# Expert phase: gathered-row transposes widened to full 128-row tiles, with the unused rows of the third tile set to zero

A Trainium2 kernel in raw Bass, reviewed for correctness before it was run.

## The reference

~~~python
import jax, jax.numpy as jnp
from jax import lax
import numpy as np
D_MODEL = 1024
BATCH = 1
SEQ = 512
DEPTH = 1
DEC_BATCH = 1
DEC_SEQ = 2048
PAST_LEN = 128
N_Q_HEADS = 8
N_KV_HEADS = 2
HEAD_DIM = 64
WINDOW = 128
ATTN_BLOCK = 128
GLA_HEADS = 4
GLA_HEAD_K = 64
GLA_HEAD_V = 128
GLA_GATE_RANK = 16
GLA_GATE_NORMALIZER = 16.0
GLA_CHUNK = 16
N_EXPERTS = 16
EXPERT_HIDDEN = 1024
CAPACITY_FACTOR = 2
NORM_EPS = 1e-6
ATTN_Q_WIDTH = N_Q_HEADS * HEAD_DIM
ATTN_KV_WIDTH = N_KV_HEADS * HEAD_DIM
GLA_KEY_WIDTH = GLA_HEADS * GLA_HEAD_K
GLA_VAL_WIDTH = GLA_HEADS * GLA_HEAD_V
IN_SPLITS = (ATTN_Q_WIDTH, ATTN_KV_WIDTH, ATTN_KV_WIDTH, GLA_KEY_WIDTH, GLA_KEY_WIDTH,
             GLA_VAL_WIDTH, GLA_VAL_WIDTH, GLA_GATE_RANK, GLA_GATE_RANK, D_MODEL, D_MODEL)
IN_WIDTH = (ATTN_Q_WIDTH + 2 * ATTN_KV_WIDTH + 2 * GLA_KEY_WIDTH + 2 * GLA_VAL_WIDTH
            + 2 * GLA_GATE_RANK + 2 * D_MODEL)
kernel_name = 'hybrid_swa_gla_ec_encoder'
def rms_norm(x, w):
    xf = x.astype(jnp.float32)
    y = xf * lax.rsqrt(jnp.mean(xf * xf, axis=-1, keepdims=True) + NORM_EPS)
    return (y * w.astype(jnp.float32)).astype(x.dtype)
def split_cols(t):
    out, start = [], 0
    for w in IN_SPLITS:
        out.append(t[..., start:start + w])
        start += w
    return out
def alibi_slopes(n):
    return jnp.asarray([2.0 ** (-8.0 * (h + 1) / n) for h in range(n)], dtype=jnp.float32)
def windowed_gqa(q, k, v, sink):
    B, S = q.shape[0], q.shape[1]
    L = ATTN_BLOCK
    nb = S // L
    G = N_Q_HEADS // N_KV_HEADS
    qb = q.reshape(B, nb, L, N_KV_HEADS, G, HEAD_DIM)
    def band(t):
        tp = jnp.pad(t, ((0, 0), (L, L), (0, 0), (0, 0))).reshape(B, nb + 2, L, N_KV_HEADS, HEAD_DIM)
        return jnp.concatenate([tp[:, :-2], tp[:, 1:-1], tp[:, 2:]], axis=2)
    kw, vw = band(k), band(v)
    s = jnp.einsum('bnqhgd,bnkhd->bnhgqk', qb, kw).astype(jnp.float32) * (HEAD_DIM ** -0.5)
    dist = jnp.arange(L)[:, None] - jnp.arange(3 * L)[None, :] + L
    kpos = jnp.arange(nb)[:, None] * L + jnp.arange(3 * L)[None, :] - L
    valid = (jnp.abs(dist)[None] <= WINDOW) & ((kpos >= 0) & (kpos < S))[:, None, :]
    slopes = alibi_slopes(N_Q_HEADS).reshape(N_KV_HEADS, G)
    s = s - slopes[:, :, None, None] * jnp.abs(dist).astype(jnp.float32)
    s = jnp.where(valid[None, :, None, None], s, -jnp.inf)
    sk = sink.astype(jnp.float32).reshape(N_KV_HEADS, G)[:, :, None]
    m = jnp.maximum(s.max(-1), sk)
    p = jnp.exp(s - m[..., None])
    denom = p.sum(-1) + jnp.exp(sk - m)
    o = jnp.einsum('bnhgqk,bnkhd->bnqhgd', (p / denom[..., None]).astype(v.dtype), vw)
    return o.reshape(B, S, ATTN_Q_WIDTH)
def gla_chunked(q, k, v, log_a, strict):
    B, S, H, K = q.shape
    V = v.shape[-1]
    C = GLA_CHUNK
    n = S // C
    q = q.reshape(B, n, C, H, K)
    k = k.reshape(B, n, C, H, K)
    b = jnp.cumsum(log_a.reshape(B, n, C, H, K), axis=2)
    v = v.reshape(B, n, C, H, V)
    t_idx = jnp.arange(C)
    mask = (t_idx[:, None] > t_idx[None, :]) if strict else (t_idx[:, None] >= t_idx[None, :])
    diff = b[:, :, :, None] - b[:, :, None, :]
    decay = jnp.exp(jnp.where(mask[:, :, None, None], diff, -jnp.inf))
    A = jnp.einsum('bnthk,bnshk,bntshk->bnhts', q, k, decay)
    o_intra = jnp.einsum('bnhts,bnshv->bnthv', A, v)
    b_last = b[:, :, -1]
    kv = jnp.einsum('bnchk,bnchv->bnhkv', k * jnp.exp(b_last[:, :, None] - b), v)
    def step(state, inp):
        dec, upd = inp
        return dec[..., None] * state + upd, state
    _, s_prev = lax.scan(step, jnp.zeros((B, H, K, V), jnp.float32),
                         (jnp.exp(b_last).transpose(1, 0, 2, 3), kv.transpose(1, 0, 2, 3, 4)))
    s_prev = s_prev.transpose(1, 0, 2, 3, 4)
    o_inter = jnp.einsum('bnchk,bnhkv->bnchv', q * jnp.exp(b), s_prev)
    return (o_intra + o_inter).reshape(B, S, H, V)
def token_mixer(h, p, l):
    B, S, _ = h.shape
    f32 = jnp.float32
    (aq, ak, av, gq, gk, gv, gr, glf, glb, ga, gg) = split_cols(h @ p['w_in'][l])
    attn = windowed_gqa(aq.reshape(B, S, N_Q_HEADS, HEAD_DIM), ak.reshape(B, S, N_KV_HEADS, HEAD_DIM),
                        av.reshape(B, S, N_KV_HEADS, HEAD_DIM), p['attn_sink'][l])
    gq = gq.reshape(B, S, GLA_HEADS, GLA_HEAD_K).astype(f32) * (GLA_HEAD_K ** -0.5)
    gk = gk.reshape(B, S, GLA_HEADS, GLA_HEAD_K).astype(f32)
    gv = gv.reshape(B, S, GLA_HEADS, GLA_HEAD_V).astype(f32)
    la_f = jax.nn.log_sigmoid((glf @ p['gla_wa2_fwd'][l] + p['gla_ba_fwd'][l]).astype(f32)) / GLA_GATE_NORMALIZER
    la_b = jax.nn.log_sigmoid((glb @ p['gla_wa2_bwd'][l] + p['gla_ba_bwd'][l]).astype(f32)) / GLA_GATE_NORMALIZER
    la_f = la_f.reshape(B, S, GLA_HEADS, GLA_HEAD_K)
    la_b = la_b.reshape(B, S, GLA_HEADS, GLA_HEAD_K)
    o_f = gla_chunked(gq, gk, gv, la_f, False)
    o_b = gla_chunked(gq[:, ::-1], gk[:, ::-1], gv[:, ::-1], la_b[:, ::-1], True)[:, ::-1]
    o_g = rms_norm(o_f + o_b, p['gla_norm'][l]).astype(h.dtype).reshape(B, S, GLA_VAL_WIDTH) * jax.nn.silu(gr)
    merged = (jax.nn.sigmoid(ga) * (attn @ p['w_branch_attn'][l])
              + jax.nn.sigmoid(gg) * (o_g @ p['w_branch_gla'][l]))
    return merged @ p['w_out'][l]
def expert_choice_ffn(h, w_router, w_gate, w_up, w_down):
    B, S, D = h.shape
    T = B * S
    cap = CAPACITY_FACTOR * T // N_EXPERTS
    xf = h.reshape(T, D)
    aff = jax.nn.softmax((xf @ w_router).astype(jnp.float32), axis=-1)
    g, idx = lax.top_k(aff.T, cap)
    xs = xf[idx]
    hid = jax.nn.silu(jnp.einsum('ecd,edf->ecf', xs, w_gate)) * jnp.einsum('ecd,edf->ecf', xs, w_up)
    ys = jnp.einsum('ecf,efd->ecd', hid, w_down) * g[..., None].astype(h.dtype)
    out = jnp.zeros((T, D), h.dtype).at[idx.reshape(-1)].add(ys.reshape(-1, D))
    return out.reshape(B, S, D)
def encoder_layer(x, c, p, l):
    ada = jax.nn.silu(c) @ p['w_ada'][l] + p['b_ada'][l]
    sh1, sc1, gt1, sh2, sc2, gt2 = jnp.split(ada[:, None, :], 6, axis=-1)
    h = rms_norm(x, p['norm_pre_mix'][l]) * (1 + sc1) + sh1
    x = x + gt1 * rms_norm(token_mixer(h, p, l), p['norm_post_mix'][l])
    h = rms_norm(x, p['norm_pre_ffn'][l]) * (1 + sc2) + sh2
    y = expert_choice_ffn(h, p['w_router'][l], p['w_gate_e'][l], p['w_up_e'][l], p['w_down_e'][l])
    return x + gt2 * rms_norm(y, p['norm_post_ffn'][l])
def setup_inputs(seed: int = 0) -> dict:
    key = jax.random.key(seed)
    ks = jax.random.split(key, 26)
    nrm = jax.random.normal
    D = D_MODEL
    return {
        'x_prompt': nrm(ks[0], (BATCH, SEQ, D), jnp.float32),
        'x_sample': nrm(ks[1], (DEC_BATCH, DEC_SEQ, D), jnp.float32),
        'c_prompt': nrm(ks[2], (BATCH, D), jnp.float32),
        'c_sample': nrm(ks[3], (DEC_BATCH, D), jnp.float32),
        'w_ada': nrm(ks[4], (DEPTH, D, 6 * D), jnp.float32) * (0.5 * D ** -0.5),
        'b_ada': nrm(ks[5], (DEPTH, 6 * D), jnp.float32) * 0.02,
        'norm_pre_mix': 1.0 + 0.05 * nrm(ks[6], (DEPTH, D), jnp.float32),
        'norm_post_mix': 1.0 + 0.05 * nrm(ks[7], (DEPTH, D), jnp.float32),
        'w_in': nrm(ks[8], (DEPTH, D, IN_WIDTH), jnp.float32) * D ** -0.5,
        'attn_sink': nrm(ks[9], (DEPTH, N_Q_HEADS), jnp.float32) * 0.5,
        'gla_wa2_fwd': nrm(ks[10], (DEPTH, GLA_GATE_RANK, GLA_KEY_WIDTH), jnp.float32) * GLA_GATE_RANK ** -0.5,
        'gla_ba_fwd': nrm(ks[11], (DEPTH, GLA_KEY_WIDTH), jnp.float32) * 0.1,
        'gla_wa2_bwd': nrm(ks[12], (DEPTH, GLA_GATE_RANK, GLA_KEY_WIDTH), jnp.float32) * GLA_GATE_RANK ** -0.5,
        'gla_ba_bwd': nrm(ks[13], (DEPTH, GLA_KEY_WIDTH), jnp.float32) * 0.1,
        'gla_norm': 1.0 + 0.05 * nrm(ks[14], (DEPTH, GLA_HEAD_V), jnp.float32),
        'w_branch_attn': nrm(ks[15], (DEPTH, ATTN_Q_WIDTH, D), jnp.float32) * ATTN_Q_WIDTH ** -0.5,
        'w_branch_gla': nrm(ks[16], (DEPTH, GLA_VAL_WIDTH, D), jnp.float32) * GLA_VAL_WIDTH ** -0.5,
        'w_out': nrm(ks[17], (DEPTH, D, D), jnp.float32) * D ** -0.5,
        'norm_pre_ffn': 1.0 + 0.05 * nrm(ks[18], (DEPTH, D), jnp.float32),
        'norm_post_ffn': 1.0 + 0.05 * nrm(ks[19], (DEPTH, D), jnp.float32),
        'w_router': nrm(ks[20], (DEPTH, D, N_EXPERTS), jnp.float32) * D ** -0.5,
        'w_gate_e': nrm(ks[21], (DEPTH, N_EXPERTS, D, EXPERT_HIDDEN), jnp.float32) * D ** -0.5,
        'w_up_e': nrm(ks[22], (DEPTH, N_EXPERTS, D, EXPERT_HIDDEN), jnp.float32) * D ** -0.5,
        'w_down_e': nrm(ks[23], (DEPTH, N_EXPERTS, EXPERT_HIDDEN, D), jnp.float32) * EXPERT_HIDDEN ** -0.5,
    }
def reference(x_prompt, x_sample, c_prompt, c_sample, w_ada, b_ada, norm_pre_mix, norm_post_mix, w_in,
              attn_sink, gla_wa2_fwd, gla_ba_fwd, gla_wa2_bwd, gla_ba_bwd, gla_norm, w_branch_attn,
              w_branch_gla, w_out, norm_pre_ffn, norm_post_ffn, w_router, w_gate_e, w_up_e, w_down_e):
    p = dict(w_ada=w_ada, b_ada=b_ada, norm_pre_mix=norm_pre_mix, norm_post_mix=norm_post_mix, w_in=w_in,
             attn_sink=attn_sink, gla_wa2_fwd=gla_wa2_fwd, gla_ba_fwd=gla_ba_fwd, gla_wa2_bwd=gla_wa2_bwd,
             gla_ba_bwd=gla_ba_bwd, gla_norm=gla_norm, w_branch_attn=w_branch_attn, w_branch_gla=w_branch_gla,
             w_out=w_out, norm_pre_ffn=norm_pre_ffn, norm_post_ffn=norm_post_ffn, w_router=w_router,
             w_gate_e=w_gate_e, w_up_e=w_up_e, w_down_e=w_down_e)
    y_prompt = x_prompt
    for l in range(DEPTH):
        y_prompt = encoder_layer(y_prompt, c_prompt, p, l)
    y_sample = x_sample
    for l in range(DEPTH):
        y_sample = encoder_layer(y_sample, c_sample, p, l)
    return (y_prompt, y_sample)
_drawn_inputs = setup_inputs
def setup_inputs(seed=0):
    import zlib
    import numpy as np
    out = dict(_drawn_inputs(seed))
    spreads = {}
    factors = {'attn_sink': 2.794, 'norm_post_ffn': 3.988}
    for name, (base, spread) in spreads.items():
        noise = np.random.default_rng([zlib.crc32(name.encode()), seed]).standard_normal(out[name].shape)
        drawn = base * np.exp(spread * noise) if base else spread * noise
        out[name] = __import__('jax').numpy.asarray(drawn.astype(out[name].dtype))
    for name, factor in factors.items():
        out[name] = (out[name] * factor).astype(out[name].dtype)
    return out
~~~

## The kernel before

This version passed the check below.

Parts that the change does not touch are left out, as marked.

~~~python
from contextlib import ExitStack
import concourse.bass as bass
from concourse import mybir
from concourse.alu_op_type import AluOpType as ALU
ACT = mybir.ActivationFunctionType
AX = mybir.AxisListType.X
F32 = mybir.dt.float32
F32R = mybir.dt.float32r
BF16 = mybir.dt.bfloat16
I32 = mybir.dt.int32
U32 = mybir.dt.uint32
P = 128
D = 1024
KD = D // P
N_PROMPT, N_SAMPLE = 512, 2048
T = N_PROMPT + N_SAMPLE
BLK = 512
NB = T // BLK
TPB = BLK // P
NT = T // P
EPS = 1e-6
N_Q_HEADS, HEAD_DIM = 8, 64
ATTN_Q, ATTN_KV = 512, 128
GLA_K, GLA_V, RANK = 256, 512, 16
C_AQ, C_AK, C_AV = 0, 512, 640
C_GQ, C_GK, C_GV, C_GR = 768, 1024, 1280, 1792
C_GL, C_GA, C_GG = 2304, 2336, 3360
N_EXP, HID = 16, 1024
CAP_P, CAP_S = 2 * N_PROMPT // N_EXP, 2 * N_SAMPLE // N_EXP
CAP = CAP_P + CAP_S
WCH = 2048
# ... lines 32 to 47 left out
class Mem:
# ... lines 49 to 54 left out
    def sb(self, name, shape, dt=F32):
        return self.stack.enter_context(self.nc.sbuf_tensor(f"{self.name}_{name}", shape, dt))
    def ps(self, name, shape, dt=F32):
        return self.stack.enter_context(self.nc.psum_tensor(f"{self.name}_{name}", shape, dt))
    def sem(self, name):
        self.sems.append(self.stack.enter_context(self.nc.semaphore(f"{self.name}_{name}")))
# ... lines 61 to 71 left out
def constants(nc, K):
    K.ident = K.sb("ident", [P, P])
    K.a1 = K.sb("a1", [P, NB, KD])
    K.b1 = K.sb("b1", [P, NB, KD])
# ... lines 76 to 86 left out
def phase_front(nc, K, I, S):
    CW, NCH = 256, 2 * D // 256
    with Mem(nc, "front") as M:
# ... lines 90 to 110 left out
        with nc.Block() as block:
# ... lines 112 to 128 left out
            def _(pool):
                pool.memset(K.ident[:], 0.0).then_inc(s_id, 1)
                pool.memset(K.neghalf[:], -0.5)
                pool.memset(cS[:], 0.0)
                pool.memset(eye[:], 0.0).then_inc(s_id, 1)
                pool.wait_ge(s_id, 2)
                pool.affine_select(out=K.ident[:], in_=K.ident[:], compare_op=ALU.not_equal, fill=1.0,
                                   base=0, pattern=[[-1, P]], channel_multiplier=1).then_inc(s_id, 1)
                pool.affine_select(out=eye[:], in_=eye[:], compare_op=ALU.not_equal, fill=1.0,
# ... lines 138 to 164 left out
            def _(pe):
# ... lines 166 to 177 left out
                def turn(k):
# ... lines 179 to 182 left out
                    for t in range(TPB):
                        ins = pe.transpose(bank[k][:, t * P:(t + 1) * P], x[:, t, k * P:(k + 1) * P], K.ident[:])
                    ins.then_inc(s_t, 1)
                pe.wait_ge(s_silu, 1)
# ... lines 187 to 229 left out
CHUNKS = ["kv", "q01", "q23", "l", "gq", "gk", "gv0", "gv1", "gr01", "gr23"]
BLOCK_UNITS = [("k", 0, 0), ("v", 0, 0), ("q", 0, 1), ("vt", 0, None), ("q", 1, 1), ("q", 2, 2), ("q", 3, 2), ("l", 0, 3),
# ... lines 232 to 234 left out
NU = len(BLOCK_UNITS)
ACT_KINDS = ("k", "v", "vt", "q", "gq", "gk", "gv")
N_ACT = sum(kind in ACT_KINDS for kind, _i, _c in BLOCK_UNITS)
TURNS = {4: 0, 11: 1, 15: 2, 18: 3}
SQUARES = {1: 0, 7: 1, 10: 2, 16: 3}
NORMS = {2: 0, 8: 1, 13: 2, 17: 3}
EVICTS = {5: 0, 12: 1, 16: 2, 19: 3}
N_ADA = 16
ADA = {j: n for n, j in enumerate([j for j, u in enumerate(BLOCK_UNITS) if u[0] not in ("la", "vt")][2:N_ADA + 2])}
# ... lines 244 to 269 left out
def phase_proj_attn(nc, K, I, S):
    NH, KV, HD, W = N_Q_HEADS, 2, HEAD_DIM, 3 * P
    G = NH // KV
    FAR = -1e30
    NX = NT * G
    NCH = len(CHUNKS)
    BANKS, RING = 3, 3
    MID, END = attention_plan()
    ORDER, UNIT_NO = unit_order()
    CW = 256
    with Mem(nc, "pa") as M:
# ... lines 281 to 355 left out
        with nc.Block() as block:
# ... lines 357 to 753 left out
            def _(pe):
# ... lines 755 to 784 left out
                def turn(x):
# ... lines 786 to 789 left out
                    for n in range(KV):
                        for j in range(hi - lo):
                            ins = pe.transpose(p_t[n][:, j * P:(j + 1) * P], pr[:, x % 2, n, at + j * P:at + (j + 1) * P], K.ident[:])
                    ins.then_inc(s_t, 1)
                def pv(t):
# ... lines 795 to 811 left out
                def turn_x(i, half):
# ... lines 813 to 815 left out
                    for k in range(4 * half, 4 * half + 4):
                        ins = pe.transpose(pu[n % BANKS][:, k % 4 * P:(k % 4 + 1) * P], x[:, i % 2, k * P:(k + 1) * P], K.ident[:])
                    ins.then_inc(s_unit, 1)
                def ada_rows(i):
# ... lines 820 to 829 left out
                for b in range(NB):
                    for j, (kind, i, c) in enumerate(BLOCK_UNITS):
# ... lines 832 to 842 left out
                        elif kind == "vt":
                            pe.wait_ge(s_evac, evac_no(b, 1))
                            for t in range(TPB):
                                mm = pe.transpose(bank[:, t * P:(t + 1) * P], vT[:, t * P:(t + 1) * P], K.ident[:])
                        elif kind == "l":
                            s, m = c % 2, 2 * RANK
# ... lines 849 to 887 left out
def phase_gla(nc, K, I, S):
    HV, NLEV = GLA_V // 4, 7
    SB_, SF, KF = NLEV, NLEV + 1, NLEV
    DIRECT = 2
    NG = NLEV - DIRECT
    NBW = NT - 2
    BACK = [t for t in range(NT - 1, 0, -1) if t != N_PROMPT // P]
    N_U = 16 * NB
    FIRST_U, PER = 20, 3
    WB, RING, SG = 3, 3, 4
    with Mem(nc, "gla") as M:
        L = M.sb("L", [P, 2, 4, P + 1])
        B = M.sb("B", [P, 2, 4, P + 1])
# ... lines 901 to 904 left out
        X = M.sb("X", [P, 2, 2, NLEV + 2, 2, P])
        dec = M.sb("dec", [P, 2, 4])
        A = M.sb("A", [P, 2, 2, 2, P])
# ... lines 908 to 931 left out
        PAIRS = (NG + 1) // 2
        DVE_LEVELS = 6
# ... lines 934 to 999 left out
        with nc.Block() as block:
# ... lines 1001 to 1417 left out
            def _(pe):
# ... lines 1419 to 1428 left out
                def b_turn(n):
                    pe.wait_ge(b_k, n + 1)
                    wait(pe, b_te, n)
                    for c in range(2):
                        ins = pe.transpose(p_k[:, c], X[:, n % 2, 1, SB_, c], K.ident[:])
                    ins.then_inc(b_t, 1)
                unit(0)
# ... lines 1436 to 1450 left out
                def turn_out(t):
                    pe.wait_ge(f_on, t + 1)
                    wait(pe, f_og, t)
                    for h in range(4):
                        ins = pe.transpose(p_f[:, h], on[:, t % 2, h], K.ident[:])
                    ins.then_inc(f_t, 1)
                def levels(t, n):
# ... lines 1458 to 1479 left out
                def turn_keys(t):
                    wait(pe, f_kte, t)
                    wait(pe, f_S, t)
                    for c in range(2):
                        ins = pe.transpose(p_k[:, c], X[:, t % 2, 1, KF, c], K.ident[:])
                    ins.then_inc(f_kt, 1)
                def state_product(t):
# ... lines 1487 to 1531 left out
def phase_mix(nc, K, I, S):
    NM, NUB = 12, 24
    BANKS, RAW, WB = 5, 3, 3
    LAST = NB - 1
    with Mem(nc, "mix") as M:
# ... lines 1537 to 1595 left out
        with nc.Block() as block:
# ... lines 1597 to 1898 left out
            def _(pe):
                def turn_x1(b, t):
                    n = b * TPB + t
                    pe.wait_ge(s_x1, n + 1)
                    for i in range(2):
                        wait(pe, s_te, 2 * n - 1 + i)
                        for k in range(4 * i, 4 * i + 4):
                            ins = pe.transpose(p_x[i][:, k % 4], mix[:, t, k * P:(k + 1) * P], K.ident[:])
                        ins.then_inc(s_t, 1)
                def logits(b, t):
# ... lines 1909 to 1965 left out
def phase_route(nc, K, I, S):
    GE = 2 * N_EXP
    PT = N_PROMPT // P
    STEPS = 15
    NZ = 4
    with Mem(nc, "route") as M:
# ... lines 1972 to 1995 left out
        with nc.Block() as block:
# ... lines 1997 to 2004 left out
            def _(pool):
                pool.memset(zero[:], 0.0).then_inc(s_z, 1)
                pool.memset(ones[:], 1.0)
                pool.memset(tri[:], 1.0)
                pool.memset(cap[:, 0:N_EXP], float(CAP_P))
                pool.memset(cap[:, N_EXP:GE], float(CAP_S))
                pool.memset(seg[:], 1.0).then_inc(s_o, 1)
# ... lines 2012 to 2074 left out
                def compare3():
                    def f(ts, cs, n):
                        g = cs.start // N_EXP
                        return dve.tensor_tensor(ge3[:, ts], aff[:, ts].unsqueeze(2).broadcast_to([P, n, 3, N_EXP]),
                                                 cand[:, g].bitcast(F32).unsqueeze(1).broadcast_to([P, n, 3, N_EXP]), ALU.is_ge)
                    return both(f)
                def both_groups(x):
                    return x[:].rearrange("p (g e) -> p g e", g=2).unsqueeze(2).broadcast_to([P, 2, 3, N_EXP])
                for n in range(STEPS):
                    compare3().then_inc(s_ge, 1)
                    link(dve.tensor_scalar(bits[:], bits[:], 2, None, ALU.logical_shift_right))
                    dve.wait_ge(s_cnt, n + 1)
                    link(dve.tensor_tensor(keep[:], p_3[:], both_groups(cap), ALU.is_ge))
                    for i in range(3):
                        link(dve.copy_predicated(thr[:], keep[:, :, i], cand[:, :, i]))
                    link(dve.tensor_tensor(cand[:], thr[:].unsqueeze(2).broadcast_to([P, 2, 3, N_EXP]), bits[:], ALU.bitwise_or))
                compare(ge, thr, ALU.is_gt)
                compare(eq, thr, ALU.is_equal).then_inc(s_ge, 1)
                dve.wait_ge(s_cnt, STEPS + 1)
                link(dve.tensor_tensor(need[:], cap[:], p_c[:], ALU.subtract))
                def ranks(n):
                    dve.wait_ge(s_cnt, STEPS + 2 + n)
                    link(dve.tensor_copy(tot[:], p_t[:].rearrange("p t e -> p e t")))
                    link(dve.tensor_tensor_scan(run[:].rearrange("p e t -> p (e t)"), seg[:].rearrange("p e t -> p (e t)"),
                                                tot[:].rearrange("p e t -> p (e t)"), 0.0, ALU.mult, ALU.add))
                    link(dve.tensor_tensor(run[:], run[:], tot[:], ALU.subtract))
                    link(dve.tensor_tensor(rank[:], p_w[:], run[:].rearrange("p e t -> p t e"), ALU.add))
                ranks(0)
                def within(ts, cs, n):
                    return dve.tensor_tensor(sel[:, ts], rank[:, ts], need[:, cs].unsqueeze(1).broadcast_to([P, n, N_EXP]),
                                             ALU.is_lt)
                link(both(within))
                link(dve.tensor_tensor(sel[:], sel[:], eq[:], ALU.mult))
                link(dve.tensor_tensor(sel[:], sel[:], ge[:], ALU.add))
                dve.tensor_copy(ge[:], sel[:]).then_inc(s_ge, 1)
                ranks(1)
                link(dve.scalar_tensor_tensor(out=rank[:], in0=rank[:], scalar=1.0, in1=sel[:], op0=ALU.add, op1=ALU.mult))
                link(dve.tensor_scalar(K.pos[:], rank[:], -1.0, None, ALU.add))
                for n in range(2):
                    dve.tensor_copy(K.vals[:, :, :, n], tok[:, n].unsqueeze(2).broadcast_to([P, NT, N_EXP]))
                src = aff
                for n in range(3):
                    link(dve.tensor_copy(K.vals[:, :, :, 2 + n], src[:]))
                    if n < 2:
                        link(dve.tensor_copy(part[:], K.vals[:, :, :, 2 + n]))
                        link(dve.tensor_tensor(rest[:], src[:], part[:], ALU.subtract))
                        src = rest
N_KEPT = 12
def final_memory(nc, K):
    K.x1 = K.sb("x1", [P, N_KEPT, D])
    K.s_x1 = K.sem("x1_kept")
    K.s_gate2 = K.sem("gate2_kept")
def phase_experts(nc, K, I, S):
    NM, NF = 12, HID // P
    ROWS = [P, P, CAP_P]
    AT = [0, P, 2 * P]
    with Mem(nc, "moe") as M:
        w_raw = M.sb("w_raw", [P, 2, WCH])
        w_hi, w_lo = M.sb("w_hi", [P, 2, WCH], F32R), M.sb("w_lo", [P, 2, WCH], F32R)
        xs = M.sb("xs", [P, 3, D])
        h2 = M.sb("h2", [P, KD, CAP])
        x_hi, x_lo = M.sb("x_hi", [P, KD, CAP], F32R), M.sb("x_lo", [P, KD, CAP], F32R)
        sg, hd = M.sb("sg", [P, 2, CAP]), M.sb("hd", [P, 2, CAP])
        h_hi, h_lo = M.sb("h_hi", [P, NF, CAP + CAP_P], F32R), M.sb("h_lo", [P, NF, CAP_S], F32R)
        ys = M.sb("ys", [P, 3, D])
        yp = M.sb("yp", [CAP_P, 512])
        oh = M.sb("oh", [P, NT, CAP_S], BF16)
        lst = M.sb("lst", [P, 3, 5])
        lf = M.sb("lf", [P, 3, 2])
        idx, gv = M.sb("idx", [P, 3], U32), M.sb("gv", [P, 3])
        ig, isc = M.sb("ig", [P, 3], U32), M.sb("isc", [P, 3], U32)
        g_now = M.sb("g_now", [P, 3])
        pg = [M.ps(f"pg{i}", [P, 512]) for i in range(4)]
        pd = [M.ps(f"pd{i}", [P, 512]) for i in range(3)]
        pr = M.ps("pr", [P, 3, 5])
        s_w, s_whi, s_wlo = [M.sem(f"w_loaded{i}") for i in range(2)], M.sem("w_hi"), M.sem("w_lo")
        s_oh, s_ls, s_lc, s_ix = M.sem("one_hot"), M.sem("list_sums"), M.sem("list_step"), M.sem("list_made")
        s_ic, s_g, s_t = M.sem("idx_copied"), M.sem("gathered"), M.sem("rows_turned")
        s_h2, s_xhi, s_xlo = M.sem("h2_made"), M.sem("x_hi"), M.sem("x_lo")
        s_u, s_sg, s_t1, s_hd = M.sem("unit_done"), M.sem("sigmoid"), M.sem("silu"), M.sem("hidden")
        s_hhi, s_hlo, s_d, s_de = M.sem("hidden_hi"), M.sem("hidden_lo"), M.sem("down_done"), M.sem("down_read")
        s_c = M.sem("down_first_half")
        s_yl, s_yp = M.sem("prompt_low"), M.sem("prompt_sum")
        s_sic, s_sc, s_gn = M.sem("scatter_idx"), M.sem("scattered"), M.sem("g_now")
        def chunk_done(eng, e, m):
            if m < 8:
                wait(eng, s_u, e * 16 + 2 * m + 2)
            elif m % 2 == 0:
                wait(eng, s_c, e * 2 + (m - 8) // 2 + 1)
            else:
                wait(eng, s_d, e * 6 + (m - 9) // 2 * 3 + 3)
        def is_exp(e, n):
            return isinstance(e, int) and e == n
        with nc.Block() as block:
            @block.sync
            def _(sp):
                gate = I["w_gate_e"][0].rearrange("e (k p) n -> e p k n", p=P)
                up = I["w_up_e"][0].rearrange("e (k p) n -> e p k n", p=P)
                down = I["w_down_e"][0].rearrange("e (k p) n -> e p k n", p=P)
                def body(e):
                    for m in range(NM):
                        wait(sp, s_wlo, e * NM + m - 1)
                        if m < 8:
                            src = (gate, up)[m % 2][e, :, :, m // 2 * 256:m // 2 * 256 + 256]
                            dst = w_raw[:, m % 2].rearrange("p (k n) -> p k n", n=256)
                        else:
                            h, g = (m - 8) // 2, m % 2
                            src = down[e, :, 4 * g:4 * g + 4, h * 512:h * 512 + 512]
                            dst = w_raw[:, m % 2].rearrange("p (k n) -> p k n", n=512)
                        sp.dma_start(dst, src).then_inc(s_w[m % 2], 16)
                        if is_exp(e, N_EXP - 1) and m < N_KEPT:
                            sp.dma_start(K.x1[:, m], S["x1"][m * P:(m + 1) * P, :]).then_inc(K.s_x1, 16)
                    if is_exp(e, 0):
                        sp.dma_start(K.gate1[:].rearrange("p g d -> p (g d)"), S["gate2"]).then_inc(K.s_gate2, 16)
                peeled(sp, N_EXP, body)
            @block.gpsimd
            def _(pool):
                def gather(e):
                    if not is_exp(e, 0):
                        wait(pool, s_sc, (e - 1) * 48)
                        held(pool, K)
                        pool.tensor_copy(isc[:], ig[:]).then_inc(s_sic, 1)
                        wait(pool, s_sic, e)
                    pool.wait_ge(s_ix, e + 1)
                    held(pool, K)
                    pool.tensor_copy(ig[:], idx[:]).then_inc(s_ic, 1)
                    pool.wait_ge(s_ic, e + 1)
                    wait(pool, s_t, e * KD)
                    for r in range(3):
                        held(pool, K)
                        pool.indirect_dma_start(out=xs[0:ROWS[r], r], out_offset=None, in_=S["xn"],
                                                in_offset=bass.IndirectOffsetOnAxis(ap=ig[0:ROWS[r], r:r + 1], axis=0))\
                            .then_inc(s_g, 16)
                def scatter(e):
                    if is_exp(e, N_EXP - 1):
                        pool.wait_ge(s_sc, e * 48)
                        pool.tensor_copy(isc[:], ig[:]).then_inc(s_sic, 1)
                    pool.wait_ge(s_sic, e + 1)
                    for r in range(3):
                        pool.wait_ge(s_de, e * 6 + 3 + r + 1)
                        held(pool, K)
                        pool.indirect_dma_start(out=S["y"], out_offset=bass.IndirectOffsetOnAxis(ap=isc[0:ROWS[r], r:r + 1], axis=0),
                                                in_=ys[0:ROWS[r], r], in_offset=None, compute_op=ALU.add).then_inc(s_sc, 16)
                def body(e):
                    if is_exp(e, 0):
                        gather(0)
                    if not is_exp(e, N_EXP - 1):
                        gather(e + 1)
                    scatter(e)
                peeled(pool, N_EXP, body)
                pool.wait_ge(s_sc, 48 * N_EXP)
            @block.scalar
            def _(act):
                def split(e, m):
                    if m >= 2:
                        chunk_done(act, e, m - 2)
                    else:
                        chunk_done(act, e - 1, NM + m - 2)
                    act.wait_ge(s_w[m % 2], (e * (NM // 2) + m // 2) * 16 + 16)
                    act.copy(w_hi[:, m % 2], w_raw[:, m % 2]).then_inc(s_whi, 1)
                def x_split(e):
                    chunk_done(act, e - 1, 7)
                    for k in range(KD):
                        act.wait_ge(s_h2, e * KD + k + 1)
                        act.copy(x_hi[:, k], h2[:, k]).then_inc(s_xhi, 1)
                def body(e):
                    if is_exp(e, 0):
                        split(0, 0)
                        x_split(0)
                    act.wait_ge(s_ix, e + 1)
                    wait(act, s_de, e * 6)
                    act.copy(g_now[:], gv[:]).then_inc(s_gn, 1)
                    for m in range(NM):
                        if m + 1 < NM:
                            split(e, m + 1)
                        elif not is_exp(e, N_EXP - 1):
                            split(e + 1, 0)
                        if m < 8:
                            for i in range(2):
                                f = e * NF + m // 2 * 2 + i
                                if m % 2 == 0:
                                    act.wait_ge(s_u, e * 16 + 2 * m + i + 1)
                                    wait(act, s_hd, f - 1)
                                    act.activation(sg[:, i], pg[i][:, 0:CAP], ACT.Sigmoid).then_inc(s_sg, 1)
                                else:
                                    act.wait_ge(s_hd, f + 1)
                                    wait(act, s_d, e * 6)
                                    act.copy(h_hi[:, m // 2 * 2 + i, 0:CAP], hd[:, i]).then_inc(s_hhi, 1)
                        elif m % 2 == 1:
                            for r in range(3):
                                h = (m - 8) // 2
                                act.wait_ge(s_gn, e + 1)
                                act.wait_ge(s_d, e * 6 + h * 3 + r + 1)
                                wait(act, s_sc, e * 48)
                                if r == 2:
                                    act.copy(yp[:], pd[2][CAP_P:2 * CAP_P, :]).then_inc(s_yl, 1)
                                    act.wait_ge(s_yp, e * 2 + h + 1)
                                src = yp[:] if r == 2 else pd[r][:]
                                act.activation(ys[0:ROWS[r], r, h * 512:(h + 1) * 512], src, ACT.Copy,
                                               scale=g_now[0:ROWS[r], r:r + 1])\
                                    .then_inc(s_de, 1)
                        if m == 10 and not is_exp(e, N_EXP - 1):
                            x_split(e + 1)
                peeled(act, N_EXP, body)
            @block.vector
            def _(dve):
                def split(e, m):
                    dve.wait_ge(s_whi, e * NM + m + 1)
                    dve.tensor_tensor(w_lo[:, m % 2], w_raw[:, m % 2], w_hi[:, m % 2].bitcast(F32),
                                      ALU.subtract).then_inc(s_wlo, 1)
                def one_hot(e, tiles):
                    wait(dve, s_ls, e)
                    for t in tiles:
                        n = CAP_P if t < N_PROMPT // P else CAP_S
                        ins = dve.tensor_scalar(oh[:, t, 0:n], K.place[:, 0:n],
                                                K.pos[:, t, bass.ds(e, 1)], None, ALU.is_equal)
                    ins.then_inc(s_oh, 1)
                def make_list(e):
                    dve.wait_ge(s_ls, e + 1)
                    dve.tensor_copy(lst[:, 0:2], pr[:, 0:2])
                    dve.tensor_copy(lst[0:CAP_P, 2], pr[0:CAP_P, 2]).then_inc(s_lc, 1)
                    dve.wait_ge(s_lc, 2 * e + 2)
                    dve.tensor_tensor(lf[:, :, 0], lst[:, :, 0], lst[:, :, 1], ALU.add)
                    dve.tensor_tensor(lf[:, :, 1], lst[:, :, 2], lst[:, :, 3], ALU.add).then_inc(s_lc, 1)
                    dve.wait_ge(s_lc, 2 * e + 3)
                    wait(dve, s_ic, e)
                    wait(dve, s_gn, e)
                    dve.tensor_copy(idx[:], lf[:, :, 0])
                    dve.tensor_tensor(gv[:], lf[:, :, 1], lst[:, :, 4], ALU.add).then_inc(s_ix, 1)
                def rows(e, k):
                    dve.wait_ge(s_t, e * KD + k + 1)
                    wait(dve, s_xlo, e * KD - KD + k + 1)
                    dve.tensor_scalar(h2[:, k, 0:CAP_S], pg[k % 4][:, 0:CAP_S], K.a2[:, 1, k:k + 1], K.b2[:, 1, k:k + 1],
                                      ALU.mult, ALU.add)
                    dve.tensor_scalar(h2[:, k, CAP_S:CAP], pg[k % 4][:, CAP_S:CAP], K.a2[:, 0, k:k + 1], K.b2[:, 0, k:k + 1],
                                      ALU.mult, ALU.add).then_inc(s_h2, 1)
                def x_split(e):
                    for k in range(KD):
                        dve.wait_ge(s_xhi, e * KD + k + 1)
                        dve.tensor_tensor(x_lo[:, k], h2[:, k], x_hi[:, k].bitcast(F32), ALU.subtract).then_inc(s_xlo, 1)
                dve.memset(lst[:], 0.0).then_inc(s_lc, 1)
                dve.wait_ge(s_lc, 1)
                def body(e):
                    more = not is_exp(e, N_EXP - 1)
                    if is_exp(e, 0):
                        one_hot(0, range(0, 10))
                        one_hot(0, range(10, NT))
                        make_list(0)
                        split(0, 0)
                        for k in range(KD):
                            rows(0, k)
                        x_split(0)
                    for m in range(NM):
                        if m + 1 < NM:
                            split(e, m + 1)
                        elif more:
                            split(e + 1, 0)
                        if m < 8 and m % 2 == 1:
                            for i in range(2):
                                f = e * NF + m // 2 * 2 + i
                                dve.wait_ge(s_sg, f + 1)
                                wait(dve, s_hlo, f - 1)
                                dve.tensor_tensor(sg[:, i], sg[:, i], pg[i][:, 0:CAP], ALU.mult).then_inc(s_t1, 1)
                                dve.wait_ge(s_t1, f + 1)
                                dve.wait_ge(s_u, e * 16 + 2 * m + i + 1)
                                dve.tensor_tensor(hd[:, i], sg[:, i], pg[2 + i][:, 0:CAP], ALU.mult).then_inc(s_hd, 1)
                            for i in range(2):
                                f = e * NF + m // 2 * 2 + i
                                dve.wait_ge(s_hhi, f + 1)
                                n = m // 2 * 2 + i
                                dve.tensor_tensor(h_lo[:, n], hd[:, i, 0:CAP_S], h_hi[:, n, 0:CAP_S].bitcast(F32), ALU.subtract)
                                dve.tensor_tensor(h_hi[:, n, CAP:CAP + CAP_P], hd[:, i, CAP_S:CAP],
                                                  h_hi[:, n, CAP_S:CAP].bitcast(F32), ALU.subtract).then_inc(s_hlo, 1)
                        if more:
                            if m in (0, 2):
                                one_hot(e + 1, range(10) if m == 0 else range(10, NT))
                            elif m == 4:
                                make_list(e + 1)
                            elif m in (8, 9):
                                for k in range(4):
                                    rows(e + 1, (m - 8) * 4 + k)
                            elif m == 10:
                                x_split(e + 1)
                        if m in (9, 11):
                            n = e * 2 + (m - 9) // 2
                            dve.wait_ge(s_yl, n + 1)
                            dve.tensor_tensor(yp[:], yp[:], pd[2][0:CAP_P, :], ALU.add).then_inc(s_yp, 1)
                peeled(dve, N_EXP, body)
            @block.tensor
            def _(pe):
                def sums(e):
                    pe.wait_ge(s_oh, 2 * e + 2)
                    wait(pe, s_ix, e)
                    tiles = range(N_PROMPT // P, NT)
                    for r in range(2):
                        for t in tiles:
                            pe.matmul(pr[:, r], oh[:, t, r * P:(r + 1) * P], K.vals[:, t, bass.ds(e, 1), :].rearrange("p a n -> p (a n)"),
                                      start=t == tiles[0], stop=t == tiles[-1])
                    for t in range(N_PROMPT // P):
                        ins = pe.matmul(pr[0:CAP_P, 2], oh[:, t, 0:CAP_P], K.vals[:, t, bass.ds(e, 1), :].rearrange("p a n -> p (a n)"),
                                        start=t == 0, stop=t == N_PROMPT // P - 1)
                    ins.then_inc(s_ls, 1)
                def turn(e, ks):
                    pe.wait_ge(s_g, e * 48 + 48)
                    for k in ks:
                        if k < 4:
                            wait(pe, s_hd, e * NF)
                        else:
                            pe.wait_ge(s_h2, e * KD + k - 3)
                        for r in range(3):
                            ins = pe.transpose(pg[k % 4][:, AT[r]:AT[r] + ROWS[r]], xs[0:ROWS[r], r, k * P:(k + 1) * P],
                                               K.ident[0:ROWS[r], 0:ROWS[r]])
                        ins.then_inc(s_t, 1)
                def body(e):
                    if is_exp(e, 0):
                        sums(0)
                        turn(0, range(KD))
                    for m in range(NM):
                        s = m % 2
                        pe.wait_ge(s_wlo, e * NM + m + 1)
                        if m < 8:
                            for i in range(2):
                                f = m // 2 * 2 + i
                                bank = pg[2 * (m % 2) + i]
                                if f >= 2:
                                    pe.wait_ge(s_t1 if m % 2 == 0 else s_hd, e * NF + f - 1)
                                for k in range(KD):
                                    if m == 0:
                                        pe.wait_ge(s_xlo, e * KD + k + 1)
                                    ws = slice(k * 256 + i * P, k * 256 + (i + 1) * P)
                                    mm = product3(pe, bank[:, 0:CAP], w_hi[:, s, ws], w_lo[:, s, ws], x_hi[:, k], x_lo[:, k],
                                                  k == 0, k == KD - 1)
                                mm.then_inc(s_u, 1)
                            if m == 3 and not is_exp(e, N_EXP - 1):
                                sums(e + 1)
                        else:
                            h, g = (m - 8) // 2, m % 2
                            for r in range(3):
                                if g == 0:
                                    wait(pe, s_de, e * 6 + h * 3 + r - 2)
                                rs = slice(AT[r], AT[r] + ROWS[r])
                                for k in range(4):
                                    f = 4 * g + k
                                    if h == 0:
                                        pe.wait_ge(s_hlo, e * NF + f + 1)
                                    ws = slice(k * 512, (k + 1) * 512)
                                    if r == 2:
                                        both = h_hi[:, f, CAP_S:CAP + CAP_P]
                                        pe.matmul(pd[2][:], both, w_hi[:, s, ws], start=f == 0, stop=False)
                                        mm = pe.matmul(pd[2][:], both, w_lo[:, s, ws], start=False, stop=f == NF - 1)
                                    else:
                                        mm = product3(pe, pd[r][:], h_hi[:, f, rs], h_lo[:, f, rs],
                                                      w_hi[:, s, ws], w_lo[:, s, ws], f == 0, f == NF - 1)
                                if g == 1:
                                    mm.then_inc(s_d, 1)
                            if g == 0:
                                mm.then_inc(s_c, 1)
                            if m in (8, 9) and not is_exp(e, N_EXP - 1):
                                turn(e + 1, range((m - 8) * 4, (m - 8) * 4 + 4))
                peeled(pe, N_EXP, body)
def phase_final(nc, K, I, S, outs):
    NY, NO = 6, 4
    with Mem(nc, "fin") as M:
        y, x1, o = M.sb("y", [P, NY, D]), M.sb("x1", [P, NT - N_KEPT, D]), M.sb("o", [P, NO, D])
        junk = M.sb("junk", [P, NO, D], BF16)
        ss, r = M.sb("ss", [P, NT]), M.sb("r", [P, NT])
        s_st = [M.sem(f"stored{i}") for i in range(NO)]
        s_q, s_v, s_r, s_m, s_o = M.sem("squares"), M.sem("mean"), M.sem("rstd"), M.sem("normed"), M.sem("made")
        s_y, s_x = [M.sem(f"y_loaded{i}") for i in range(NY)], M.sem("x1_loaded")
        with nc.Block() as block:
            @block.sync
            def _(sp):
                for t in range(NT):
                    wait(sp, s_m, t - NY + 1)
                    sp.dma_start(y[:, t % NY], S["y"][t * P:(t + 1) * P, :]).then_inc(s_y[t % NY], 16)
            @block.scalar
            def _(act):
                for t in range(NT):
                    if t < NT - N_KEPT:
                        n = N_KEPT + t
                        act.dma_start(x1[:, t], S["x1"][n * P:(n + 1) * P, :]).then_inc(s_x, 16)
                    act.wait_ge(s_y[t % NY], 16 * (t // NY + 1))
                    wait(act, s_q, t - NO + 1)
                    act.activation(junk[:, t % NO], y[:, t % NY], ACT.Square, accum_out=ss[:, t:t + 1]).then_inc(s_q, 1)
            def store(pool, t):
                n = N_PROMPT // P
                dst = outs[0][0, t * P:(t + 1) * P, :] if t < n else outs[1][0, (t - n) * P:(t - n + 1) * P, :]
                pool.wait_ge(s_o, t + 1)
                pool.dma_start(dst, o[:, t % NO]).then_inc(s_st[t % NO], 16)
            @block.gpsimd
            def _(pool):
                for t in range(NT):
                    pool.wait_ge(s_q, t + 1)
                    pool.tensor_scalar(r[:, t:t + 1], ss[:, t:t + 1], 1.0 / D, EPS, ALU.mult, ALU.add).then_inc(s_v, 1)
                    pool.wait_ge(s_v, t + 1)
                    pool.tensor_tensor(r[:, t:t + 1], r[:, t:t + 1], K.neghalf[:, 0:1], ALU.pow).then_inc(s_r, 1)
                    if t >= 2:
                        store(pool, t - 2)
                store(pool, NT - 2)
# ... lines 2474 to 2492 left out
def encoder_layer(nc, *args):
    I = dict(zip(_INS, args))
    outs = args[len(_INS):]
    def scratch(name, shape):
        return nc.dram_tensor(f"scratch_{name}", shape, F32, kind="Internal").ap()
    S = {name: scratch(name, shape) for name, shape in (
# ... lines 2499 to 2514 left out
_INS = ['x_prompt', 'x_sample', 'c_prompt', 'c_sample', 'w_ada', 'b_ada', 'norm_pre_mix', 'norm_post_mix', 'w_in',
        'attn_sink', 'gla_wa2_fwd', 'gla_ba_fwd', 'gla_wa2_bwd', 'gla_ba_bwd', 'gla_norm', 'w_branch_attn',
        'w_branch_gla', 'w_out', 'norm_pre_ffn', 'norm_post_ffn', 'w_router', 'w_gate_e', 'w_up_e', 'w_down_e']
_OUTS = [((1, 512, 1024), 'float32'), ((1, 2048, 1024), 'float32')]
def kernel(**inputs):
# ... lines 2520 to 2525 left out
    for name in _INS:
        a = _np.ascontiguousarray(inputs[name])
        arrays[f"in_{name}_dram"] = a
        args.append(nc.dram_tensor(f"in_{name}_dram", a.shape, _mybir.dt.from_np(a.dtype), kind="ExternalInput").ap())
    for i, (shape, dtype) in enumerate(_OUTS):
        dt = _mybir.dt.from_np(_np.dtype(dtype))
        args.append(nc.dram_tensor(f"out_{i}_dram", shape, dt, kind="ExternalOutput").ap())
# ... lines 2533 to 2536 left out
~~~

## The change

Each expert's 320 gathered rows sit in `xs` as two tiles of 128 rows and one of 64, and the tensor engine turns them into `pg` before the scale and shift. The change makes all three transposes the same 128 by 128 shape with the full identity. GpSimd zeroes the 64 unused rows of the third tile once at the start of the phase, and the tensor engine waits for that on `s_rest` before its first turn. The extra 64 output columns land in a part of the PSUM bank that nothing reads.

~~~diff
--- before.py
+++ after.py
@@ -2153,8 +2153,9 @@
         s_h2, s_xhi, s_xlo = M.sem("h2_made"), M.sem("x_hi"), M.sem("x_lo")
         s_u, s_sg, s_t1, s_hd = M.sem("unit_done"), M.sem("sigmoid"), M.sem("silu"), M.sem("hidden")
         s_hhi, s_hlo, s_d, s_de = M.sem("hidden_hi"), M.sem("hidden_lo"), M.sem("down_done"), M.sem("down_read")
         s_c = M.sem("down_first_half")
+        s_rest = M.sem("unused_rows_zero")
         s_yl, s_yp = M.sem("prompt_low"), M.sem("prompt_sum")
         s_sic, s_sc, s_gn = M.sem("scatter_idx"), M.sem("scattered"), M.sem("g_now")
         def chunk_done(eng, e, m):
             if m < 8:
@@ -2214,8 +2215,9 @@
                         pool.wait_ge(s_de, e * 6 + 3 + r + 1)
                         held(pool, K)
                         pool.indirect_dma_start(out=S["y"], out_offset=bass.IndirectOffsetOnAxis(ap=isc[0:ROWS[r], r:r + 1], axis=0),
                                                 in_=ys[0:ROWS[r], r], in_offset=None, compute_op=ALU.add).then_inc(s_sc, 16)
+                pool.memset(xs[CAP_P:P, 2], 0.0).then_inc(s_rest, 1)
                 def body(e):
                     if is_exp(e, 0):
                         gather(0)
                     if not is_exp(e, N_EXP - 1):
@@ -2381,14 +2383,14 @@
                             wait(pe, s_hd, e * NF)
                         else:
                             pe.wait_ge(s_h2, e * KD + k - 3)
                         for r in range(3):
-                            ins = pe.transpose(pg[k % 4][:, AT[r]:AT[r] + ROWS[r]], xs[0:ROWS[r], r, k * P:(k + 1) * P],
-                                               K.ident[0:ROWS[r], 0:ROWS[r]])
+                            ins = pe.transpose(pg[k % 4][:, AT[r]:AT[r] + P], xs[:, r, k * P:(k + 1) * P], K.ident[:])
                         ins.then_inc(s_t, 1)
                 def body(e):
                     if is_exp(e, 0):
                         sums(0)
+                        pe.wait_ge(s_rest, 1)
                         turn(0, range(KD))
                     for m in range(NM):
                         s = m % 2
                         pe.wait_ge(s_wlo, e * NM + m + 1)
~~~

## The check

The check is the build for the chip, then a run in the instruction-level simulator with its race detector on. The run must end, and the outputs must be finite and agree with the reference within bounds. The ways it can end:

A. it passes
B. a data race: two accesses to the same memory (SBUF, PSUM or DRAM) that nothing orders, a PSUM bank conflict among them
C. a semaphore race: a wait that different increments can meet, or an increment or clear that is not ordered with a wait and can change what the wait sees
D. deadlock or hang: instructions wait on each other for ever, whether the build finds the cycle, the simulator stops, or the run times out
E. NaN or inf turns up in an output or on the way
F. wrong values: finite, but they differ from the reference by more than the check allows
G. a read of memory that was never written or still holds another tile's data, or an access out of bounds
H. the build refuses the kernel: no space, an operand or instruction that the hardware rules do not allow, or a check of the builder such as low-precision accumulation
I. the chip stops the program with an error

## The review, before the run

**Sizes.** `CAP_P` is 2·512/16 = 64, `CAP_S` is 256 and `CAP` is 320. `AT` is [0, 128, 256], so the widest transpose writes columns 256 to 383 of a `pg` tile of 512 fp32. That stays inside one 2 KiB bank. The operands become `xs[:, r, k * P:(k + 1) * P]` and `K.ident[:]`, both 128 by 128 fp32, as r = 0 and r = 1 already were.

**Rows 64 to 127 of `xs[:, 2]`.** This is the place that deserves the least trust, because these rows had no writer before.
- The only writer is now `pool.memset(xs[CAP_P:P, 2], 0.0).then_inc(s_rest, 1)`. It covers partitions 64 to 127 and all 1024 columns, so every `k` slice is covered.
- It stands at the top level of the Pool program, outside `body`, so it runs once.
- The r = 2 gather writes only `xs[0:ROWS[r], r]`, partitions 0 to 63. The zeros survive all 16 experts.

**Order of the zeroing against its reader.** `pe.wait_ge(s_rest, 1)` comes before `turn(0, range(KD))` under `is_exp(e, 0)`. That branch is taken in the peeled first trip, where `e` is an integer. The later turns follow on the same engine, and nobody rewrites these rows.

**Zeroing against the gathers.** The bytes are disjoint. In addition, Pool waits for its own later `tensor_copy` through `s_ic` before it issues the first gather, so even a coarse tracker of `xs` sees the two ordered.

**Zeroing against the previous phase.** The memset starts at once, but so do `dve.memset(lst[:], 0.0)` and the first `w_raw` load. The visible code shows no transfer of the routing phase whose completion is left to this phase. Part of that phase is not shown.

**`s_rest`.** It gets one increment and one wait with threshold 1, and no other increment can meet that wait. It is made by `M.sem`, so it joins the phase's list like the others. The phase then holds 29 semaphores of its own.

**Deadlock.** The memset waits for nothing and precedes every Pool wait. The new PE wait therefore closes no cycle.

**Reuse of `xs`.** The transposes now read 128 rows of tile 2. The next gather still waits on `wait(pool, s_t, e * KD)`. `s_t` rises once per `k`, on the r = 2 transpose, which is the last of the three. The count stays 8 per expert.

**PSUM banks.** The extra columns 320 to 383 are in a bank that the same instruction group already wrote, so bank ordering does not change.
- For `k < 4`, `wait(pe, s_hd, e * NF)` requires every hidden product of the previous expert, so all four `pg` banks have been read.
- For `k >= 4`, `s_h2 >= e * KD + k - 3` requires that `rows` has read the bank's previous contents.
- Gate products start only after `s_xlo`, which follows all of `rows`.
- Readers use `0:CAP_S`, `CAP_S:CAP` or `0:CAP`, never column 320 or above.
- No accumulation group is open in `pg` during a turn. As the Trainium skill's "PSUM — Partial Sum Buffer" page explains, a first matmul clears the accumulate bits of the whole bank on the 32-partition quadrants it writes, and the later gate and up products, which write all 128 partitions, start with that flag.

**Values.** Output columns 256 to 319 are rows 0 to 63 as before. Columns 320 to 383 are zero. The products still read `x_hi` and `x_lo` of width 320.

**Hardware rules.** GpSimd writes SBUF only, starting at partition 64 with 64 partitions, in fp32. The transpose writes fp32 from fp32.

Doubt remains only over helpers that are not shown (`held`, `peeled`, the semaphore clearing), and the change uses them no differently from the old code.

A 93%, B 2%, C 1%, D 1%, E 0.5%, F 0.5%, G 1%, H 0.7%, I 0.3%.

Forecast: A

## The result

The version failed with a data race.

~~~text
RaceCondition: Serialization hazard (Pool instruction with Q7 core 0 writing SBUF partitions 64-79 then Pool instruction with Q7 core 4 writing SBUF partitions 64-79): the earlier instruction is Pool instruction #688 and engine Pool is only synchronized with Pool instructions through #687 when the current instruction issues; two Q7 cores both reading, or both writing, the same 16 SBUF partitions at the same time can corrupt data and hang the Pool engine (seen on trn2 hardware). Make the Pool engine wait for the earlier instruction's completion before it issues the current one.
Earlier instruction:
I-22526 :  PL Memset out=[dt.float32@moe_xs_set+198656:[[3072, 64], [1, 1024]]] mode=Const constant=0  update:S[moe_unused_rows_zero]++1
Current instruction:
I-22529 :  PL TensorCopy out=[dt.uint32@moe_ig_set:[[3, 128], [1, 3]]] in=[dt.uint32@moe_idx_set:[[3, 128], [1, 3]]]  update:S[moe_idx_copied]++1
~~~

## The repair

A later version passed the same check. Against the failing version:

~~~diff
--- before.py
+++ after.py
@@ -2211,18 +2211,19 @@
                         pool.wait_ge(s_sc, e * 48)
                         pool.tensor_copy(isc[:], ig[:]).then_inc(s_sic, 1)
                     pool.wait_ge(s_sic, e + 1)
                     for r in range(3):
                         pool.wait_ge(s_de, e * 6 + 3 + r + 1)
                         held(pool, K)
                         pool.indirect_dma_start(out=S["y"], out_offset=bass.IndirectOffsetOnAxis(ap=isc[0:ROWS[r], r:r + 1], axis=0),
                                                 in_=ys[0:ROWS[r], r], in_offset=None, compute_op=ALU.add).then_inc(s_sc, 16)
                 pool.memset(xs[CAP_P:P, 2], 0.0).then_inc(s_rest, 1)
+                pool.wait_ge(s_rest, 1)
                 def body(e):
                     if is_exp(e, 0):
                         gather(0)
                     if not is_exp(e, N_EXP - 1):
                         gather(e + 1)
                     scatter(e)
                 peeled(pool, N_EXP, body)
                 pool.wait_ge(s_sc, 48 * N_EXP)
             @block.scalar
~~~

## Why

The fault lies between two GpSimd instructions. The first is the new line `pool.memset(xs[CAP_P:P, 2], 0.0).then_inc(s_rest, 1)`. The second is the first GpSimd compute instruction that the printed code runs after it, `pool.tensor_copy(ig[:], idx[:]).then_inc(s_ic, 1)` in `gather(0)`. Pool does not wait for the memset before it issues the copy.

The two write different bytes. The tool prints the memset's output at offset 198656 with a row of 3072 elements. This is 64·3072 + 2·1024, so partition 64 of `xs`, slice 2, for 64 partitions. The copy writes `ig` on 128 partitions. The clash is over which Q7 core serves which partitions.

In the message, the memset has core 0 writing partitions 64-79, while the copy has core 4 writing partitions 64-79. The pair fits a split that counts cores from the instruction's own start partition. The memset starts at 64, so its first sixteen partitions go to core 0. The copy starts at 0, so partitions 64-79 are its fifth group and go to core 4. The message prints only this pair; the general rule is an inference from it.

Order of events in the first trip:
- Pool issues the memset, its instruction #688.
- `body` calls `gather(0)`. Under `is_exp(e, 0)` the `isc` branch is skipped.
- `pool.wait_ge(s_ix, e + 1)` waits for the first list.
- `held(pool, K)` runs, and the copy issues.

The wait on `s_ix` does not cover the memset. VectorE raises `s_ix` in `make_list(0)` after `s_ls`, and TensorE raises `s_ls` in `sums(0)`. TensorE's `pe.wait_ge(s_rest, 1)` stands after `sums(0)`. So the chain that releases the copy never passes through `s_rest`. The tool says the same: Pool is "only synchronized with Pool instructions through #687 when the current instruction issues".

The later wait on `s_ic` comes too late to help, because it follows the copy that already clashes.

The repair is one line, `pool.wait_ge(s_rest, 1)`, directly after the memset. Pool now holds every later instruction until the memset has completed. A Pool instruction completes only when all eight cores are done and its writes have landed (the Trainium skill, "GPSIMD Engine Reference"). Core 4 therefore cannot start the copy on partitions 64-79 while core 0 is still writing there. This is a cure and not a silencing: it adds the very wait that the message asks for, and that version passed.

The rest of the change is untouched by the repair and passed with it: the full 128 by 128 transposes, the wider `pg` columns and TensorE's own wait on `s_rest`. That wait orders the transposes after the zeroing and has nothing to do with this hazard. After the repair it also follows from `s_g`, since the gathers are issued behind Pool's new wait. A version without it is not run.

The evidence does not settle whether the failing version would have given right values, since the check stopped at the hazard. It does not show the body of `held`. A memset over all 128 partitions, which would have the same start as the copy, is not run.

## On a chip

The tool message says that two Q7 cores writing the same 16 partitions at the same time can corrupt data and hang the Pool engine, and that this was seen on trn2 hardware. In this kernel the copy also waits for the first list, so the memset would probably have finished by then, but no line guaranteed it. This rests on the message and the code; no chip run is shown.

## The review in hindsight

The review missed the fault in the step "Pool waits for its own later `tensor_copy` through `s_ic` before it issues the first gather, so even a coarse tracker of `xs` sees the two ordered." It named the copy only as a link between the memset and the gather; the run stopped at the copy and does not show whether that link holds. It compared the memset with the readers and writers of its memory, and not with the copy itself.

Two further lines show the same gap. "The memset waits for nothing" was used only to rule out a deadlock. For `s_rest` it counted "one increment and one wait", and did not remark that no wait was on Pool.

The code offered two signs. The memset starts at partition 64, while the copy that follows covers partitions 0 to 127. And the old `gather` follows each `tensor_copy` with a wait on that copy's own semaphore (`s_sic`, then `s_ic`), which the new line does not.

The Trainium skill's "GPSIMD Engine Reference" warns that consecutive Pool instructions are not a barrier between the cores. Its example is a read of another core's write, and it gives each core fixed partitions, so the exact write-write pairing appears only in the tool message. The missing wait, together with the different start partition, was a reason to give B more than 2%.

The checks of sizes, the `s_t` count and the PSUM banks are consistent with the repaired version's pass.

## What to carry to other kernels

When a change adds a GpSimd instruction on a partial partition range, compare its start partition with those of the neighbouring Pool instructions, even where they touch other tiles. If the starts differ, different Q7 cores may serve the same partitions, and program order on Pool does not keep them apart. Put a wait on the instruction's own completion semaphore before the next Pool instruction issues. A wait on another engine does not by itself do this, and a wait on a later Pool instruction comes after that instruction has issued.
